# A change to a kernel

A Trainium2 kernel in raw Bass. Each change is traced through the code before it is run; then its result is given, and at the end why.

## The inputs

From the reference program:

~~~python
D_MODEL = 1024
BATCH = 1
SEQ = 256
DEPTH = 2
DEC_BATCH = 1
DEC_SEQ = 64
PAST_LEN = 512
CHUNK = 64
N_HEADS = 8
HEAD_DIM = 64
D_ATTN = N_HEADS * HEAD_DIM
IDX_HEADS = 8
IDX_DIM = 64
TOPK_MAX = 256
D_CONF = 512
CONF_WIDTH = 31
D_SC = 512
SC_WIDTH = 3
N_BRANCH = 3
D_BRANCH = 512
D_FF = 2816
N_EXPERTS = 8
TOP_K_EXPERTS = 2
D_FF_EXPERT = 1408
N_DENSE = (DEPTH + 1) // 2
N_MOE = DEPTH // 2
EPS = 1e-6
SPLIT_SIZES = (D_ATTN, HEAD_DIM, HEAD_DIM, IDX_HEADS * IDX_DIM, IDX_DIM, IDX_HEADS,
               2 * D_CONF, 3 * D_SC, N_BRANCH * D_MODEL)
D_IN = D_ATTN + 2 * HEAD_DIM + IDX_HEADS * IDX_DIM + IDX_DIM + IDX_HEADS + 2 * D_CONF + 3 * D_SC + N_BRANCH * D_MODEL
kernel_name = "streaming_hybrid_dsa_conformer_shortconv"
~~~

The reference program's inputs, by name, type and shape:

~~~text
x_prompt: float32 [1, 256, 1024]
x_sample: float32 [1, 64, 1024]
cache_k: float32 [2, 1, 512, 64]
cache_v: float32 [2, 1, 512, 64]
cache_idx_k: float32 [2, 1, 512, 64]
state_conv_conformer: float32 [2, 1, 30, 512]
state_conv_short: float32 [2, 1, 2, 512]
c_prompt: float32 [1, 1024]
c_sample: float32 [1, 1024]
w_ada: float32 [2, 1024, 6144]
b_ada: float32 [2, 6144]
g_norm_mix: float32 [2, 1024]
g_norm_ffn: float32 [2, 1024]
w_in: float32 [2, 1024, 6856]
w_dw_conf: float32 [2, 31, 512]
b_dw_conf: float32 [2, 512]
ln_conf_g: float32 [2, 512]
ln_conf_b: float32 [2, 512]
w_dw_short: float32 [2, 3, 512]
w_branch: float32 [2, 3, 512, 1024]
w_out: float32 [2, 1024, 1024]
w_ffn_in: float32 [1, 1024, 5632]
w_ffn_out: float32 [1, 2816, 1024]
w_router: float32 [1, 1024, 8]
b_router: float32 [1, 8]
w_exp_in: float32 [1, 8, 1024, 2816]
w_exp_out: float32 [1, 8, 1408, 1024]
g_final: float32 [1024]
~~~

## The kernel

This version passes the check below. Parts that the changes do not touch are left out, as marked.

~~~python
from contextlib import ExitStack
import numpy as np
import concourse.bass as bass
from concourse import mybir
F32 = mybir.dt.float32
F32R = mybir.dt.float32r
U32 = mybir.dt.uint32
I32 = mybir.dt.int32
ALU = mybir.AluOpType
ACT = mybir.ActivationFunctionType
AX = mybir.AxisListType.X
P = 128
D = 1024
DC = D // P
TP, TS = 256, 64
T = TP + TS
TW = T + TS
DEPTH = 2
# ... lines 19 to 21 left out
NH, HD = 8, 64
# ... lines 23 to 26 left out
BC = DB // P
CW, SW = 31, 3
DFF, DFE, NE = 2816, 1408, 8
FC, EC = DFF // P, DFE // P
# ... lines 31 to 48 left out
R_BADA, R_GMIX, R_GFFN, R_BDW, R_LNG, R_LNB, R_WSH, R_GFIN = 0, 48, 56, 64, 68, 72, 76, 88
NROWS = 96
SLOTS = 4
# ... lines 52 to 68 left out
NOUT = len(OUT_ROWS) - 1
NFFN = FC + 2 * NOUT
SPLIT = ([("glu", 0), ("glu", 1), ("qkv", 2), ("qkv", 4), ("qkv", 3), ("glu", 2), ("glu", 3), ("qkv", 5), ("qkv", 6)]
# ... lines 72 to 84 left out
ADA_AT_FFN = {1: (0, 10), 4: (0, 11), 7: (1, 0), 10: (1, 1), 13: (1, 2), 16: (1, 3), 19: (1, 4), 21: (1, 5)}
def plan():
    ring, pair, tmp, side = {}, {}, {}, {}
# ... lines 88 to 99 left out
    for l in range(DEPTH):
        for j in range(2):
            chunk("qkv", l, j)
            if j in ADA_AT_QKV[l]:
                ada(l, ADA_AT_QKV[l][j])
        for s, (stage, j) in enumerate(SPLIT[:NPROJ]):
            chunk(stage, l, j)
            if s in ADA_AT_SPLIT[l]:
                for h in range(2):
                    side[l, 2 * ADA_AT_SPLIT[l][s] + h] = len(side)
        for stage in ("short", "attn", "conf", "out"):
            for j in range(4):
# ... lines 112 to 118 stand in the diff
            for k in range(NFFN):
                if k < FC:
                    chunk("ffn", l, k)
                else:
                    ring["ffn", l, k] = n
                    n += 1
                if k in ADA_AT_FFN:
                    ada(*ADA_AT_FFN[k])
        else:
            for k in range(CPP):
                chunk("moe", l, k)
    return ring, pair, tmp, side
def build(nc, x_prompt, x_sample, cache_k, cache_v, cache_idx_k, state_conv_conformer, state_conv_short,
# ... lines 132 to 135 left out
    ring_no, pair_no, tmp_before, side_no = plan()
    with ExitStack() as ctx:
        def sb(name, shape, dt=F32):
            return ctx.enter_context(nc.sbuf_tensor(name, shape, dt))
        def sem(name):
            return ctx.enter_context(nc.semaphore(name))
        xT = sb("xT", [P, DC, T])
        tok = sb("tok", [P, 3 * D])
        loads = ctx.enter_context(ExitStack())
        ring = loads.enter_context(nc.sbuf_tensor("ring", [P, SLOTS, SLOT], F32))
        loads.close()
        ring_lo = sb("ring_lo", [P, SLOTS, SLOT], F32R)
# ... lines 148 to 151 left out
        tmp = early.enter_context(nc.sbuf_tensor("tmp", [P, 2, 2, T], F32))
# ... lines 153 to 157 left out
        rstd = sb("rstd", [P, T])
# ... lines 159 to 162 left out
        mods = sb("mods", [P, DEPTH, 48, 2])
        gain = sb("gain", [P, DEPTH, 2, DC, 2])
# ... lines 165 to 181 left out
        def mb(name, shape, dt=F32):
            return mixer.enter_context(nc.sbuf_tensor(name, shape, dt))
        loads = ctx.enter_context(ExitStack())
        hT = loads.enter_context(nc.sbuf_tensor("hT", [P, DC, T], F32))
# ... lines 186 to 209 left out
        h_hi = dense.enter_context(nc.sbuf_tensor("h_hi", [P, DC, T], F32R))
        h_lo = dense.enter_context(nc.sbuf_tensor("h_lo", [P, DC, T], F32R))
# ... lines 212 to 216 left out
        def eb(name, shape, dt=F32):
            return experts.enter_context(nc.sbuf_tensor(name, shape, dt))
# ... lines 219 to 267 left out
        def we_raw(k):
            u = k % MSLOTS
            return ring[:, u, :] if u < SLOTS else more[:, u - SLOTS, :]
        def we_lo(k):
            u = k % MSLOTS
            return ring_lo[:, u, :] if u < SLOTS else more_lo[:, u - SLOTS, :]
# ... lines 274 to 287 left out
        def ada_rows(l, k):
            buf = side[:, side_no[l, k] % SIDES, :] if (l, k) in side_no else ring[:, ring_no["ada", l, k] % SLOTS, :]
# ... lines 290 to 294 left out
        mmp = ctx.enter_context(nc.psum_tensor("mmp", [P, 4, 512], F32))
        lg = ctx.enter_context(nc.psum_tensor("lg", [P, 1024], F32))
        px = ctx.enter_context(nc.psum_tensor("px", [P, 512], F32))
        py = ctx.enter_context(nc.psum_tensor("py", [P, 512], F32))
        consts_ready = sem("consts_ready")
        w_full = [sem(f"w_full{i}") for i in range(SLOTS)]
        side_full = [sem(f"side_full{i}") for i in range(SIDES)]
        ada_done = sem("ada_done")
        e_full = [sem(f"e_full{i}") for i in range(MSLOTS)]
        chunk_done = sem("chunk_done")
        slot_free = [sem(f"slot_free{i}") for i in range(SLOTS)]
# ... lines 306 to 311 stand in the diff
        hT_lo_ready = sem("hT_lo_ready")
        half_done = sem("half_done")
        merged_hi_ready = sem("merged_hi_ready")
        merged_lo_ready = sem("merged_lo_ready")
        xg_split = sem("xg_split")
        hidT_split = sem("hidT_split")
        pair_evac = sem("pair_evac")
        tmp_ready = sem("tmp_ready")
        tmp_free = sem("tmp_free")
        c_loaded = sem("c_loaded")
# ... lines 322 to 331 left out
        x_ready = sem("x_ready")
# ... lines 333 to 335 left out
        xn_step = sem("xn_step")
        xn_ready = sem("xn_ready")
        h_ready = sem("h_ready")
# ... lines 339 to 413 left out
        def slot_view(slot, k, n):
            return ring[:, slot, 0:k * n].rearrange("p (k n) -> p k n", k=k)
# ... lines 416 to 447 left out
        def _(sp):
            def load(n, parts, it=None, fills=1):
                if it is not None:
                    sp.wait_ge(slot_free[n % SLOTS], it * fills + n // SLOTS)
                elif n >= SLOTS:
                    sp.wait_ge(slot_free[n % SLOTS], n // SLOTS)
                assert len(parts) == 2
                for dst, src in parts:
                    sp.dma_start(dst, src).then_inc(w_full[n % SLOTS], 16)
            def halves(v, src, k):
                return [(v[:, 0:k // 2], src[:, 0:k // 2]), (v[:, k // 2:k], src[:, k // 2:k])]
            def cols(n, src, c0, k=DC, width=2 * P):
# ... lines 460 to 491 left out
            for l in range(DEPTH):
# ... lines 493 to 543 left out
                else:
# ... lines 545 to 562 left out
                    for k in range(CPP):
                        if k < SLOTS:
                            sp.wait_ge(slot_free[k], (n0 - 1 - k) // SLOTS + 1)
                        elif k < MSLOTS:
                            sp.wait_ge(x_ready, DC // 2 * (2 * l + 2))
                        else:
                            sp.wait_ge(chunk_done, n0 + k - MSLOTS + 1)
# ... lines 570 to 575 left out
                    def pass_loads(p, is_last):
# ... lines 577 to 579 left out
                        for k in range(CPP):
                            sp.wait_ge(chunk_done, p * CPP + (n0 + k - MSLOTS + 1))
# ... lines 582 to 589 left out
        def _(pool):
# ... lines 591 to 603 left out
            for l in range(DEPTH):
                pool.wait_ge(cache_copied, 7)
                if l > 0:
                    pool.wait_ge(x_ready, DC // 2 * (2 * l + 1))
# ... lines 608 to 612 left out
                for stage, buf, op, os in (("glu", u_conf, UC_P, UC_S), ("cxs", u_short, US_P, US_S)):
                    for j in range(BC):
                        t = tmp_before[stage, l] + j
                        pool.wait_ge(tmp_ready, t + 1)
# ... lines 617 to 620 left out
                        nc.gpsimd.sem_inc(tmp_free, 1)
# ... lines 622 to 632 left out
            nc.gpsimd.sem_inc(y_free, 1)
            with pool.Fori(0, last) as p:
                pool.wait_ge(y_saved, p * 16 + 16)
                nc.gpsimd.sem_inc(y_free, 1)
            pool.wait_ge(xg_stored, 16 * 6)
            for c, (dst, landed) in enumerate(((x_tok, early_rows), (y_late, late_rows))):
                if c == 1:
                    pool.wait_ge(y_saved, last * 16 + 16)
                    nc.gpsimd.sem_inc(y_free, 1)
# ... lines 642 to 645 left out
        def _(pe):
# ... lines 647 to 650 left out
            def w_wait(n, it=None):
                if it is None:
                    pe.wait_ge(w_full[n % SLOTS], 32 * (n // SLOTS + 1))
                else:
                    pe.wait_ge(w_full[n % SLOTS], it * 32 + 32 * (n // SLOTS + 1))
            def pair_wait(q):
                if q >= 2:
                    pe.wait_ge(pair_evac, q - 1)
            def pair_chunk(stage, l, j, rhs, k=DC, blocks=((0, P), (P, P)), each=None, width=2 * P):
                n, q = ring_no[stage, l, j], pair_no[stage, l, j]
                w_wait(n)
                pair_wait(q)
                v = slot_view(n % SLOTS, k, width)
                for b, (c0, m) in enumerate(blocks):
                    for i in range(k):
                        if each is not None and b == 0:
                            each(i)
                        ins = nc.tensor.matmul(mmp[0:m, 2 * (q % 2) + b, 0:T], v[:, i, c0:c0 + m], rhs(i),
                                               start=(i == 0), stop=(i == k - 1))
                ins.then_inc(chunk_done, 1)
            def three(out, w_hi, w_lo, x_hi, x_lo, is_first, is_last):
                nc.tensor.matmul(out, w_hi, x_hi, start=is_first, stop=False)
                nc.tensor.matmul(out, w_hi, x_lo, start=False, stop=False)
                return nc.tensor.matmul(out, w_lo, x_hi, start=False, stop=is_last)
            def split_chunk(l, s, between, x_lo):
# ... lines 676 to 678 left out
                pair_wait(q)
                for r in range(2):
# ... lines 681 to 683 left out
                    hi, lo = [x.rearrange("p (k n) -> p k n", k=4)
# ... lines 685 to 695 left out
                    ins.then_inc((half_done, chunk_done)[r], 1)
            def ada_pair(l, m):
                g = ADA_PAIRS * l + m
                if g >= ADA_PAIRS + ADA_AHEAD:
                    pe.wait_ge(mods_added, g)
                elif g >= ADA_LATE:
                    pe.wait_ge(mods_added, g - 1)
                elif g >= ADA_FIRST:
                    pe.wait_ge(mods_added, g)
                elif g >= 3:
                    pe.wait_ge(mods_added, g - 2)
                sums = ada_sums(l, m)
                for h in range(2):
                    beside = (l, 2 * m + h) in side_no
                    if beside:
                        n = side_no[l, 2 * m + h]
                        pe.wait_ge(side_full[n % SIDES], 32 * (n // SIDES + 1))
                    else:
                        w_wait(ring_no["ada", l, 2 * m + h])
                    v = ada_rows(l, 2 * m + h)
                    for i in range(4):
                        for b in range(4):
                            ins = nc.tensor.matmul(sums[32 * b:32 * b + 32, :], c32[:, 4 * h + i, :],
                                                   v[:, i, P * b:P * (b + 1)], start=(h == 0 and i == 0),
                                                   stop=(h == 1 and i == 3))
                    ins.then_inc(ada_done if beside else chunk_done, 1)
# ... lines 722 to 732 left out
            def h_rhs(i):
                return hT[:, i, :]
            def h_each(k):
                return lambda i: pe.wait_ge(h_ready, DC * k + i + 1)
            batch = [0]
            def pro(trs):
# ... lines 739 to 742 left out
                for out, in_, k in trs(mmp[:, b % 4, :]):
# ... lines 744 to 777 left out
                                                      hraw[0:SH, l, 1, j * P:(j + 1) * P], ident[0:SH, 0:SH])
                    ins.then_inc(cache_tr, 1)
            pe.wait_ge(c_ready, 1)
            ada_pair(0, 0)
            norm_sums(0)
            for m in range(1, ADA_FIRST):
                ada_pair(0, m)
                ada_turn(0, m - 1)
            ada_turn(0, ADA_FIRST - 1)
            for l in range(DEPTH):
# ... lines 788 to 795 stand in the diff
                    if l == 0:
                        pe.wait_ge(cache_copied, 7)
                    pe.wait_ge(pair_evac, pair_no["qkv", l, 4] + 1)
                    for t in range(3):
                        bank = (lg[:, 0:512], lg[:, 512:1024], px)[t]
                        for dst, src, k in ((0, kT, P), (P, ikT, P), (2 * P, viwT, HD + NH)):
                            ins = nc.tensor.transpose(bank[:, dst:dst + k], src[0:k, t * P:(t + 1) * P],
                                                      ident[0:k, 0:k])
                        ins.then_inc(kv_tr, 1)
                def score_head(h):
                    s = slice(HD * (h % 2), HD * (h % 2) + HD)
# ... lines 807 to 811 left out
                    nc.tensor.matmul(py[:, P:P + TP], q[:, P:TP], ikT[s, 0:TP], start=True, stop=True)
                    qs = q[:, TP:TP + 2 * TS]
# ... lines 814 to 816 left out
                def state_transposes():
# ... lines 818 to 820 left out
                    for s, (buf, c0, w) in enumerate(((u_conf, UC_P + TP - CH, CH), (u_conf, UC_S + TS - CH, CH),
                                                      (u_short, US_P + TP - SH, SH), (u_short, US_S + TS - SH, SH))):
# ... lines 823 to 826 left out
                def logits(u):
                    g = NUNITS * l + u
                    pe.wait_ge(lm_done, g) if g else None
                    if u < 8:
                        t, p, keys = u // 4, u % 4, P * (u // 4 + 1)
                        for h in range(2):
                            s = slice(HD * h, HD * h + HD)
                            ins = nc.tensor.matmul(lg[:, h * 512:h * 512 + keys], qT[s, p, t * P:(t + 1) * P],
                                                   kT[s, 0:keys], start=True, stop=True)
                    else:
                        for h in range(2):
                            s = slice(HD * h, HD * h + HD)
                            for a, b in ((0, PAST), (PAST, NKS)):
                                ins = nc.tensor.matmul(lg[s, a:b], qT[s, u - 8, TP:T], kTs[s, l, a:b],
# ... lines 841 to 882 left out
                for s in range(NPROJ):
# ... lines 884 to 903 left out
                    if s in ADA_AT_SPLIT[l]:
                        ada_pair(l, ADA_AT_SPLIT[l][s])
                    if s == S_STATE:
                        state_transposes()
                for j in range(4):
# ... lines 909 to 912 left out
                    pair_chunk("short", l, j, lambda i: shortT[:, i, :], BC)
                for j in range(4):
                    if j == 0:
                        pe.wait_ge(conv_ready, l + 1)
                        group(px[:, 0:TP], [(ones[:], conv[:, c, 0:TP]) for c in range(BC)])
                        group(px[:, TP:T], [(ones[:], conv[:, c, UC_S - CH:UC_S - CH + TS])
                                            for c in range(BC)]).then_inc(ln_sum, 1)
                        pe.wait_ge(attn_copied, NUNITS * (l + 1))
                    if j == 1:
                        pe.wait_ge(ln_sq, l + 1)
                        group(py[:, 0:T], [(ones[:], hT[:, BC + c, :]) for c in range(BC)]).then_inc(ln_ss, 1)
                    pair_chunk("attn", l, j, lambda i: attnT[:, i, :], BC)
                for j in range(4):
                    pair_chunk("conf", l, j, lambda i: confT[:, i, :], BC,
                               each=(lambda i: pe.wait_ge(conf_ready, BC * l + i + 1)) if j == 0 else None)
                for j in range(4):
                    split_chunk(l, NPROJ + j, lambda: None, merged_lo)
                    if j >= 1:
                        norm_sums(2 * l + 1, (2 * j - 2, 2 * j - 1))
                norm_sums(2 * l + 1, (DC - 2, DC - 1))
                if l % 2 == 0:
                    def split_weights(k, rows, width):
# ... lines 935 to 941 stand in the diff
                            for b in range(2):
# ... lines 943 to 950 stand in the diff
                            h, r = (k - FC) // NOUT, (k - FC) % NOUT
                            r0, r1 = OUT_ROWS[r], OUT_ROWS[r + 1]
                            if k == FC:
                                pe.wait_ge(pair_evac, pair_no["ffn", l, FC - 1] + 1)
                            if k == FC + NOUT:
                                pe.wait_ge(mods_added, ADA_PAIRS + ADA_AHEAD)
                            hi, lo = split_weights(k, r1 - r0, 4 * P)
                            if h == 0:
                                pe.wait_ge(hid_ready, r1)
                            for f in range(r0, r1):
                                for b in range(4):
                                    c = slice(b * P, (b + 1) * P)
                                    ins = three(out_bank(h, b), hi[:, f - r0, c], lo[:, f - r0, c], hid_hi[:, f, :],
                                                hid_lo[:, f, :], f == 0, f == FC - 1)
                        ins.then_inc(chunk_done, 1)
                        if k - 1 in ADA_AT_FFN:
                            ada_turn(*ADA_AT_FFN[k - 1])
                        if k in ADA_AT_FFN:
                            ada_pair(*ADA_AT_FFN[k])
                else:
                    for c in range(DC):
                        pe.wait_ge(h_ready, DC * (2 * l + 1) + c + 1)
                    pe.wait_ge(router_loaded, 32)
                    for t in range(3):
                        m = P if t < 2 else TS
                        ts = slice(t * P, t * P + m)
                        ins = group(px[0:m, t * NE:(t + 1) * NE],
                                    [(hT[:, c, ts], wr[:, c, :]) for c in range(DC)] + [(ones[0:1, 0:m], br[0:1, :])])
                    ins.then_inc(rt_done, 1)
                    for b in range(6):
# ... lines 981 to 984 left out
                        for j in range(4):
                            ins = nc.tensor.transpose(mmp[0:m, b % 4, j * P:(j + 1) * P],
                                                      hT[:, 4 * g + j, t * P:t * P + m], ident[:])
# ... lines 988 to 1006 left out
                    base = NFFN
# ... lines 1008 to 1015 left out
                    def run_pass(p, is_last):
# ... lines 1017 to 1020 left out
                        def three(bank, x_hi, x_lo, w_hi, w_lo, is_first, is_last):
                            nc.tensor.matmul(bank, x_hi, w_hi, start=is_first, stop=False)
                            nc.tensor.matmul(bank, x_hi, w_lo, start=False, stop=False)
                            return nc.tensor.matmul(bank, x_lo, w_hi, start=False, stop=is_last)
                        pe.wait_ge(xg_split, p + 1)
                        k = 0
                        for g, w in enumerate(GW):
                            for role in range(2):
# ... lines 1029 to 1034 left out
                                for r in range(0, DC, 4):
                                    hi, lo = weights(k, 4, w)
# ... lines 1037 to 1039 left out
                                    ins.then_inc(chunk_done, 1)
# ... lines 1041 to 1045 left out
                        for f0, f1 in zip(OUT_AT, OUT_AT[1:]):
                            hi, lo = weights(k, f1 - f0, D)
# ... lines 1048 to 1054 left out
                            ins.then_inc(chunk_done, 1)
# ... lines 1056 to 1075 left out
            pe.wait_ge(h_ready, DC * 5)
# ... lines 1077 to 1086 left out
        def _(act):
            copy = nc.scalar.copy
# ... lines 1089 to 1107 left out
            def ada_evac(l, m):
                g = ADA_PAIRS * l + m
                for h in range(2):
                    if (l, 2 * m + h) in side_no:
                        act.wait_ge(ada_done, side_no[l, 2 * m + h] + 1)
                    else:
                        chunk_wait(ring_no["ada", l, 2 * m + h])
                if g >= 2:
                    act.wait_ge(mod_tr, g - 1)
                copy(modrow[:, g % 2, :], ada_sums(l, m)).then_inc(mod_copied, 1)
            def mods_bias(l, m):
                act.wait_ge(mod_tr, ADA_PAIRS * l + m + 1)
                for b in range(4):
                    j = 4 * m + b
                    ins = nc.scalar.activation(mods[:, l, j, :], ada_turned(l, m)[:, 32 * b:32 * b + 2], ACT.Identity,
                                               bias=vec[:, l, R_BADA + j:R_BADA + j + 1])
                ins.then_inc(mods_added, 1)
            def square(k, j):
                act.wait_ge(x_ready, DC // 2 * k + j + 1)
                c = slice(2 * j, 2 * j + 2)
                nc.scalar.activation(sq(k)[:, c, :], xT[:, c, :], ACT.Square).then_inc(sq_ready, 1)
            def norm_std(k):
                act.wait_ge(sum_ready, k + 1)
                nc.scalar.activation(std[:], py[:, 0:T], ACT.Sqrt, scale=1.0 / D,
                                     bias=eps[:, 0:1]).then_inc(std_ready, 1)
            def norm_scale(k, gain_of, shift_of):
                for c in range(DC):
                    act.wait_ge(xn_ready, DC * k + c + 1)
                    b = shift_of(c)
                    nc.scalar.activation(hT[:, c, 0:TP], hT[:, c, 0:TP], ACT.Identity, scale=gain_of(c),
                                         bias=0.0 if b is None else b).then_inc(h_ready, 1)
            def norm(k, gain_of, shift_of, pairs=range(DC // 2)):
                for j in pairs:
                    square(k, j)
                norm_std(k)
                norm_scale(k, gain_of, shift_of)
            def chunk_wait(n, split=False):
                act.wait_ge(chunk_done, n + 1)
                if not split:
                    act.sem_inc(slot_free[n % SLOTS], 1)
# ... lines 1148 to 1151 left out
            def to_tmp(stage, l, j, f0, f1, t, split=False):
                chunk_wait(ring_no[stage, l, j], split)
                if t >= 2:
                    act.wait_ge(tmp_free, t - 1)
                nc.scalar.activation(tmp[:, t % 2, 0, :], pair(stage, l, j, 0), f0)
                nc.scalar.activation(tmp[:, t % 2, 1, :], pair(stage, l, j, 1), f1).then_inc(tmp_ready, 1)
                act.wait_ge(tmp_ready, t + 1)
                act.sem_inc(pair_evac, 1)
            for l in range(DEPTH):
                def gain_of(which):
                    return lambda c: gain[:, l, which, c, 0:1]
                def shift_of(which):
                    return lambda c: mods[:, l, 24 * which + c, 0:1]
# ... lines 1165 to 1178 left out
                for c in range(DC):
                    act.wait_ge(h_ready, DC * 2 * l + c + 1)
                    copy(hT_hi[:, c, :], hT[:, c, :]).then_inc(hT_hi_ready, 1)
                for j, (dst, dst_s) in enumerate(((kT, kTs), (ikT, ikTs))):
                    chunk_wait(ring_no["qkv", l, j])
                    copy(dst[:, 0:T], pair("qkv", l, j, 0))
                    copy(dst[:, T:TW], pair("qkv", l, j, 0)[:, TP:T])
                    copy(dst_s[:, l, PAST:NKS], pair("qkv", l, j, 0)[:, TP:T]).then_inc(pair_evac, 1)
                def mix_high(s, r):
                    n = ring_no[(SPLIT[s][0], l, SPLIT[s][1])]
                    act.wait_ge(w_full[n % SLOTS], 32 * (n // SLOTS + 1))
                    if s >= 2 and r == 0:
                        act.wait_ge(half_done, NSPLIT * l + s - 1)
                    if s >= 2 and r == 1:
                        act.wait_ge(chunk_done, ring_no[(SPLIT[s - 2][0], l, SPLIT[s - 2][1])] + 1)
                    copy(mix_hi(l, s, r), mix_rows(ring, l, s, r)).then_inc(mix_hi_ready, 1)
# ... lines 1195 to 1199 left out
                def kv_copies():
                    if l:
                        act.wait_ge(stored, 16 * 10 * l)
                    for t in range(3):
                        act.wait_ge(kv_tr, 3 * l + t + 1)
                        bank = (lg[:, 0:512], lg[:, 512:1024], px)[t]
                        copy(kvtok[:, t, :], bank[:, 0:328]).then_inc(kv_copied, 1)
# ... lines 1207 to 1211 left out
                def relu_head(h):
# ... lines 1213 to 1217 left out
                    nc.scalar.activation(rel[:, h % 2, P + TP:960], lg[:, 0:NKS], ACT.Relu,
                                         scale=HD ** -0.5).then_inc(rel_ready, 1)
                def evac(stage, j):
# ... lines 1221 to 1224 left out
                    chunk_wait(ring_no[stage, l, j])
# ... lines 1226 to 1240 left out
                    ins.then_inc(pair_evac, 1)
                def state_copies():
                    for s, (w, dst) in enumerate(((CH, pconf), (CH, sconf), (SH, pshort), (SH, sshort))):
                        act.wait_ge(st_tr, 4 * l + s + 1)
                        bank = (lg[:, 0:512], lg[:, 512:1024], px, py)[s]
                        copy(st_out[0:w, s, :], bank[0:w, :]).then_inc(st_copied, 1)
                        act.wait_ge(st_copied, 4 * l + s + 1)
                        act.dma_start(dst[l, 0], st_out[0:w, s, :]).then_inc(stored, 16)
                def attn_copy(u):
# ... lines 1250 to 1254 left out
                    copy(dst, src).then_inc(attn_copied, 1)
# ... lines 1256 to 1312 left out
                for j in range(4):
                    if j < len(TICKS_SHORT):
                        unit_tick(TICKS_SHORT[j])
                    to_tmp("short", l, j, ACT.Copy, ACT.Copy, tmp_before["short", l] + j)
                for j in range(4):
                    if j == 0:
                        act.wait_ge(xc_ready, l + 1)
                        nc.scalar.activation(hT[:, BC:2 * BC, :], hT[:, 0:BC, :], ACT.Square).then_inc(ln_sq, 1)
                    to_tmp("attn", l, j, ACT.Copy, ACT.Copy, tmp_before["attn", l] + j)
                    if j == 0:
                        act.wait_ge(ln_ss, l + 1)
                        nc.scalar.activation(std[:], py[:, 0:T], ACT.Sqrt, scale=1.0 / DB,
                                             bias=eps[:, 0:1]).then_inc(ln_std, 1)
                act.wait_ge(ln_n, l + 1)
                for c in range(BC):
                    ins = nc.scalar.activation(confT[:, c, :], hT[:, c, :], ACT.Silu,
                                               scale=vec[:, l, R_LNG + c:R_LNG + c + 1],
                                               bias=vec[:, l, R_LNB + c:R_LNB + c + 1]).then_inc(conf_ready, 1)
                def high(k):
                    size = ffn_size(k)
                    n = ring_no["ffn", l, k]
                    act.wait_ge(w_full[n % SLOTS], 32 * (n // SLOTS + 1))
                    if k >= 2:
                        act.wait_ge(chunk_done, ring_no["ffn", l, k - 2] + 1)
                    copy(wd_hi[:, k % 2, 0:size], ring_flat(n, size)).then_inc(hi_ready, 1)
                def merged_high(j):
                    act.wait_ge(merged_ready, 4 * l + j + 1)
                    c = slice(2 * j, 2 * j + 2)
                    copy(hT_hi[:, c, :], merged[:, c, :]).then_inc(merged_hi_ready, 1)
                for stage in ("conf", "out"):
                    for j in range(4):
                        if stage == "out" and j < 2:
                            mix_high(NPROJ + 2 + j, 0)
                        if stage == "out" and j >= 1:
                            square(2 * l + 1, j - 1)
# ... lines 1348 to 1354 stand in the diff
                            merged_high(j - 1)
                        if stage == "conf" and 1 <= j < 3:
                            for r in range(2):
                                mix_high(NPROJ + j - 1, r)
# ... lines 1359 to 1365 stand in the diff
                        if k + 2 < NFFN:
                            high(k + 2)
                        if k in ADA_AT_FFN:
                            ada_evac(*ADA_AT_FFN[k])
                else:
                    norm(2 * l + 1, gain_of(1), shift_of(1), pairs=(3,))
                    act.wait_ge(stored, 16 * 10 * DEPTH)
                    for b in range(6):
                        t, g = b // 2, b % 2
                        m = P if t < 2 else TS
                        act.wait_ge(ht_tr, b + 1)
                        copy(x_tok[0:m, t, g * 512:(g + 1) * 512], mmp[0:m, b % 4, :]).then_inc(ht_copied, 1)
                    n0, base = ring_no["moe", l, 0], NFFN
                    def high(k, p=None):
# ... lines 1380 to 1383 left out
                        else:
                            act.wait_ge(e_full[k % MSLOTS], p * (32 * CPP // MSLOTS) + full)
                            act.wait_ge(chunk_done, p * CPP + (n0 + k - AHEAD + 1))
                        copy(we_hi(k)[:, 0:sizes[kk]], we_raw(k)[:, 0:sizes[kk]]).then_inc(hi_ready, 1)
                    def gathered():
                        copy(xg_hi[:], lg[:, :].rearrange("p (c s) -> p c s", c=DC)).then_inc(xg_ready, 1)
                    def hid_copy(b):
                        w = min(4, EC - 4 * b)
                        copy(hidT_hi[:, 4 * b:4 * b + w, :],
# ... lines 1393 to 1404 left out
                    act.sem_inc(y_evac, 1)
                    def run_pass(p, is_last):
                        for k in range(CPP):
                            act.wait_ge(chunk_done, p * CPP + (n0 + k + 1))
                            if k in (1, 5, 9):
                                g = k // 4
                                w = GW[g]
                                nc.scalar.activation(hid_tok[:, 512 * g:512 * g + w], mmp[:, 2 * (g % 2), 0:w],
# ... lines 1413 to 1437 left out
                    for t in range(3):
                        m = P if t < 2 else TS
                        nc.scalar.activation(x_tok[0:m, t, :], x_tok[0:m, t, :], ACT.Copy,
                                             scale=w_ab[0:m, 0, t:t + 1]).then_inc(early_scaled, 1)
# ... lines 1442 to 1451 left out
        def _(dve):
            V = nc.vector
            steps = [0]
            def link(ins):
                steps[0] += 1
                ins.then_inc(dve_step, 1)
                dve.wait_ge(dve_step, steps[0])
# ... lines 1459 to 1474 left out
            dve.sem_inc(x_ready, DC // 2)
# ... lines 1476 to 1491 left out
            def mods_add(l, m):
# ... lines 1493 to 1497 left out
                dve.sem_inc(mods_added, 1)
# ... lines 1499 to 1503 left out
            def norm_stats(k):
                dve.wait_ge(std_ready, k + 1)
                link(V.reciprocal(rstd[:], std[:]))
            def norm_apply(k):
                for c in range(DC + 1):
                    if c < DC:
                        V.tensor_tensor(hT[:, c, :], xT[:, c, :], rstd[:], ALU.mult).then_inc(xn_step, 1)
                    if c > 0:
                        dve.wait_ge(xn_step, DC * k + c)
                        j, cols = c - 1, hT[:, c - 1, TP:T]
# ... lines 1514 to 1518 left out
                        ins.then_inc(xn_ready, 1)
            def norm(k):
                norm_stats(k)
                norm_apply(k)
# ... lines 1523 to 1525 left out
            for l in range(DEPTH):
# ... lines 1527 to 1532 left out
                def mix_low(s, r):
                    dve.wait_ge(mix_hi_ready, 2 * (NSPLIT * l + s) + r + 1)
                    V.tensor_tensor(mix_rows(ring_lo, l, s, r), mix_rows(ring, l, s, r),
                                    mix_hi(l, s, r).bitcast(F32), ALU.subtract).then_inc(mix_lo_ready, 1)
                def hT_lows(cs):
                    dve.wait_ge(chunk_done, ring_no["qkv", l, 1] + 1)
                    for c in cs:
                        dve.wait_ge(hT_hi_ready, DC * l + c + 1)
                        V.tensor_tensor(hT_lo[:, c, :], hT[:, c, :], hT_hi[:, c, :].bitcast(F32),
                                        ALU.subtract).then_inc(hT_lo_ready, 1)
# ... lines 1543 to 1590 left out
                def short_gate():
                    dve.wait_ge(pair_evac, pair_no["bgate", l, 1] + 1)
# ... lines 1593 to 1595 left out
                    dve.sem_inc(short_ready, 1)
# ... lines 1597 to 1613 left out
                def unit(u, count):
# ... lines 1615 to 1630 left out
                    if u < 8:
                        link(V.reciprocal(prec[:], psums[:]))
                        v3 = prob[:, 0:2 * keys].rearrange("p (h k) -> p h k", h=2)
                        V.tensor_tensor(v3, v3, prec[:].unsqueeze(2).broadcast_to([P, 2, keys]),
                                        ALU.mult).then_inc(prob_ready, 1)
                    else:
                        link(V.reciprocal(prec[:, 0:1], psums[:, 0:1]))
                        V.tensor_scalar(prob[:], prob[:], prec[:, 0:1], None, ALU.mult).then_inc(prob_ready, 1)
# ... lines 1639 to 1672 left out
                def merge(stage, j, gate0, is_first):
                    t = tmp_before[stage, l] + j
                    dve.wait_ge(tmp_ready, t + 1)
# ... lines 1676 to 1678 left out
                    if is_first:
                        V.tensor_tensor(dst, both, g_ap, ALU.mult).then_inc(tmp_free, 1)
                        dve.wait_ge(tmp_free, t + 1)
                    else:
                        link(V.tensor_tensor(both, both, g_ap, ALU.mult))
                        V.tensor_tensor(dst, dst, both, ALU.add).then_inc(tmp_free, 1)
                        dve.wait_ge(tmp_free, t + 1)
                dve.wait_ge(tmp_free, tmp_before["short", l])
                for j in range(4):
                    conv_taps(len(taps) if j == 3 else TAPS_SHORT)
                    if j == 3:
                        dve.sem_inc(conv_ready, 1)
                    merge("short", j, 2 * DC, True)
                for j in range(4):
                    if j == 0:
                        dve.wait_ge(ln_sum, l + 1)
                        link(V.tensor_scalar(mean[:], px[:, 0:T], 1.0 / DB, None, ALU.mult))
                        for src, ts in segs(conv, 0, UC_S - CH):
                            ins = V.tensor_tensor(hT[:, 0:BC, ts], src, bcast(mean[:, ts], BC, ts.stop - ts.start),
                                                  ALU.subtract)
                            link(ins)
                        dve.sem_inc(xc_ready, 1)
                    merge("attn", j, 0, False)
                    if j == 0:
                        dve.wait_ge(ln_std, l + 1)
                        link(V.reciprocal(rstd[:], std[:]))
                        V.tensor_tensor(hT[:, 0:BC, :], hT[:, 0:BC, :], bcast(rstd[:], BC, T),
                                        ALU.mult).then_inc(ln_n, 1)
                def merged_low(j):
                    dve.wait_ge(merged_hi_ready, 4 * l + j + 1)
                    c = slice(2 * j, 2 * j + 2)
                    V.tensor_tensor(merged_lo[:, c, :], merged[:, c, :], hT_hi[:, c, :].bitcast(F32),
                                    ALU.subtract).then_inc(merged_lo_ready, 1)
                for j in range(4):
                    merge("conf", j, DC, False)
                    dve.sem_inc(merged_ready, 1)
# ... lines 1715 to 1720 left out
                def add_to_x(j, src, which):
                    for s, ts in enumerate((slice(0, TP), slice(TP, T))):
                        ins = V.scalar_tensor_tensor(xT[:, j, ts], src[:, ts], mods[:, l, 24 * which + 16 + j, s:s + 1],
                                                     xT[:, j, ts], ALU.mult, ALU.add)
                    return ins
                def low(k):
                    n = ring_no["ffn", l, k]
                    size = ffn_size(k)
                    dve.wait_ge(hi_ready, k + 1)
                    V.tensor_tensor(wd_lo[:, k % 2, 0:size], ring[:, n % SLOTS, 0:size],
                                    wd_hi[:, k % 2, 0:size].bitcast(F32), ALU.subtract).then_inc(lo_ready, 1)
                    dve.wait_ge(lo_ready, k + 1)
                    dve.sem_inc(slot_free[n % SLOTS], 1)
                dve.wait_ge(mods_added, (ADA_LATE, DEPTH * ADA_PAIRS)[l])
                gains(l, 1)
                for j in range(4):
                    if j < 2:
                        for r in range(2):
                            mix_low(NPROJ + 2 + j, r)
                    if j == 3 and l % 2 == 0:
# ... lines 1741 to 1758 stand in the diff
                            dve.wait_ge(tmp_ready, t + 1)
                            V.tensor_tensor(hidf[:, k % 2, :], tmp[:, t % 2, 0, :], tmp[:, t % 2, 1, :],
                                            ALU.mult).then_inc(tmp_free, 1)
                            dve.wait_ge(tmp_free, t + 1)
                            V.tensor_copy(hid_hi[:, k, :], hidf[:, k % 2, :]).then_inc(hid_step, 1)
                            dve.wait_ge(hid_step, k + 1)
                            V.tensor_tensor(hid_lo[:, k, :], hidf[:, k % 2, :], hid_hi[:, k, :].bitcast(F32),
                                            ALU.subtract).then_inc(hid_ready, 1)
                        elif (k - FC) % NOUT == NOUT - 1:
                            h = (k - FC) // NOUT
                            dve.wait_ge(chunk_done, ring_no["ffn", l, k] + 1)
                            for b in range(4):
                                ins = add_to_x(4 * h + b, out_bank(h, b), 1)
                                if b % 2:
                                    link(ins)
                                    dve.sem_inc(x_ready, 1)
                        if k + 2 < NFFN:
                            low(k + 2)
                        if k - 2 in ADA_AT_FFN:
                            mods_add(*ADA_AT_FFN[k - 2])
                    gains(1, 0)
                else:
                    norm(2 * l + 1)
# ... lines 1782 to 1788 left out
                    link(V.tensor_scalar(pass_no, no, -(NE - 1.0), None, ALU.add))
                    link(V.tensor_scalar(pass_k, no, NE - 1.5, None, ALU.is_lt))
                    link(V.tensor_tensor(pass_k, pass_k, no, ALU.mult))
# ... lines 1792 to 1804 left out
                    V.tensor_tensor(member, chosen[:, 0], chosen[:, 1], ALU.add).then_inc(member_ready, 1)
                    V.tensor_tensor(gap, top_t[:, :, 1], top_t[:, :, 0], ALU.subtract).then_inc(gap_ready, 1)
# ... lines 1807 to 1809 left out
                    link(V.scalar_tensor_tensor(row_0, rank[:, :, 0:1], 1.0, member[:, :, 0:1], ALU.add, ALU.mult))
                    link(V.tensor_scalar(row_0, row_0, -1.0, None, ALU.add))
# ... lines 1812 to 1838 left out
                    dve.sem_inc(passes_ready, 1)
                    n0, base = ring_no["moe", l, 0], NFFN
                    def low(k, p=None):
# ... lines 1842 to 1844 left out
                        V.tensor_tensor(we_lo(k)[:, 0:size], we_raw(k)[:, 0:size], we_hi(k)[:, 0:size].bitcast(F32),
                                        ALU.subtract).then_inc(lo_ready, 1)
                    def low_gathered(count):
                        dve.wait_ge(xg_ready, count)
                        V.tensor_tensor(xg_lo[:], lg[:, :].rearrange("p (c s) -> p c s", c=DC), xg_hi[:].bitcast(F32),
                                        ALU.subtract).then_inc(xg_split, 1)
                    def low_hid(b, count):
                        w = min(4, EC - 4 * b)
                        dve.wait_ge(hidT_ready, count)
                        V.tensor_tensor(hidT_lo[:, 4 * b:4 * b + w, :],
                                        (px, py, px)[b][:, 0:w * P].rearrange("p (f s) -> p f s", f=w),
                                        hidT_hi[:, 4 * b:4 * b + w, :].bitcast(F32),
                                        ALU.subtract).then_inc(hidT_split, 1)
# ... lines 1858 to 1871 left out
                    dve.sem_inc(ab_ready, 1)
                    last = dve.value_load(pass_i[0:1, NP:NP + 1], min_val=NE - 1, max_val=NP - 1)
                    def run_pass(p, is_last):
                        for k in range(CPP):
                            if k in (3, 7, 11):
                                g = k // 4
                                dve.wait_ge(chunk_done, p * CPP + (n0 + k + 1))
                                dve.wait_ge(silu_ready, p * 3 + (g + 1))
                                h = hid_tok[:, 512 * g:512 * g + GW[g]]
                                V.tensor_tensor(h, h, mmp[:, 2 * (g % 2) + 1, 0:GW[g]], ALU.mult).then_inc(hg_ready, 1)
# ... lines 1882 to 1894 left out
                    for t in range(3):
                        m = P if t < 2 else TS
                        dve.wait_ge(early_scaled, t + 1)
                        V.scalar_tensor_tensor(y_late[0:m, t, :], y_late[0:m, t, :], w_ab[0:m, 1, t:t + 1],
                                               x_tok[0:m, t, :], ALU.mult, ALU.add).then_inc(rows_summed, 1)
                    for c in range(DC):
                        dve.wait_ge(sum_tr, c + 1)
                        ins = add_to_x(c, sum_bank(c)[:, 0:T], 1)
                        if c % 2:
                            link(ins)
                            dve.sem_inc(x_ready, 1)
            norm(4)
            for b in range(6):
# ... lines 1908 to 1910 left out
                V.tensor_copy(x_tok[0:m, t, g * 512:(g + 1) * 512], mmp[0:m, b % 4, :]).then_inc(y_copied, 1)
# ... lines 1912 to 1934 left out
~~~

## The check

Each version is built for the chip and then run in the instruction-level simulator with its race detector on. The run must end, and the outputs must be finite and agree with the reference within bounds. A version can fail by a data race, a semaphore race, a deadlock, NaN or inf, wrong values, a read of memory that it has not written, or a refusal by the build. The simulator fills memory that was never written with NaN and refuses most reads of bytes that still belong to an earlier tile.

## Change 1, to the kernel above

~~~diff
--- before.py
+++ after.py
@@ -112,7 +112,7 @@
                 chunk(stage, l, j)
         for stage in ("glu", "cxs", "short", "attn", "conf", "out"):
             tmp[stage, l] = t
-            t += 4
+            t += 4 if stage != "out" else 3
         if l % 2 == 0:
             tmp["ffn_in", l] = t
             t += FC
@@ -306,6 +306,7 @@
         hi_ready = sem("hi_ready")
         lo_ready = sem("lo_ready")
         hl_ready = sem("hl_ready")
+        hh_ready = sem("hh_ready")
         mix_hi_ready = sem("mix_hi_ready")
         mix_lo_ready = sem("mix_lo_ready")
         hT_hi_ready = sem("hT_hi_ready")
@@ -788,8 +789,17 @@
                 if l:
                     pe.wait_ge(x_ready, DC // 2 * 2 * l + 3)
                     norm_sums(2 * l)
-                pair_chunk("qkv", l, 0, h_rhs, blocks=((0, P),), width=P, each=h_each(2 * l))
-                pair_chunk("qkv", l, 1, h_rhs, blocks=((0, P),), width=P)
+                for j in range(2):
+                    w_wait(ring_no["qkv", l, j])
+                    pair_wait(pair_no["qkv", l, j])
+                for i in range(DC):
+                    pe.wait_ge(h_ready, DC * 2 * l + i + 1)
+                    for j in range(2):
+                        ins = nc.tensor.matmul(mmp[:, 2 * (pair_no["qkv", l, j] % 2), 0:T],
+                                               slot_view(ring_no["qkv", l, j] % SLOTS, DC, P)[:, i, :], hT[:, i, :],
+                                               start=(i == 0), stop=(i == DC - 1))
+                        if i == DC - 1:
+                            ins.then_inc(chunk_done, 1)
                 ada_pair(l, ADA_AT_QKV[l][1])
                 def kv_transposes():
                     pe.wait_ge(mods_added, ADA_PAIRS * l + ADA_AT_QKV[l][1] + 1)
@@ -935,7 +945,21 @@
                         pe.wait_ge(lo_ready, k + 1)
                         return [w[:, k % 2, 0:rows * width].rearrange("p (k n) -> p k n", k=rows)
                                 for w in (wd_hi, wd_lo)]
-                    for k in range(NFFN):
+                    firsts = [split_weights(k, DC, 2 * P) for k in range(2)]
+                    for k in range(2):
+                        pair_wait(pair_no["ffn", l, k])
+                    for i in range(DC):
+                        pe.wait_ge(hl_ready, i + 1)
+                        for k in range(2):
+                            hi, lo = firsts[k]
+                            for b in range(2):
+                                c = slice(b * P, (b + 1) * P)
+                                ins = three(mmp[:, 2 * (pair_no["ffn", l, k] % 2) + b, 0:T], hi[:, i, c], lo[:, i, c],
+                                            h_hi[:, i, :], h_lo[:, i, :], i == 0, i == DC - 1)
+                            if i == DC - 1:
+                                ins.then_inc(chunk_done, 1)
+                    ada_pair(*ADA_AT_FFN[1])
+                    for k in range(2, NFFN):
                         if k < FC:
                             hi, lo = split_weights(k, DC, 2 * P)
                             pair_wait(pair_no["ffn", l, k])
@@ -943,8 +967,6 @@
                                 out = mmp[:, 2 * (pair_no["ffn", l, k] % 2) + b, 0:T]
                                 c = slice(b * P, (b + 1) * P)
                                 for i in range(DC):
-                                    if k == 0 and b == 0:
-                                        pe.wait_ge(hl_ready, i + 1)
                                     ins = three(out, hi[:, i, c], lo[:, i, c], h_hi[:, i, :], h_lo[:, i, :], i == 0,
                                                 i == DC - 1)
                         else:
@@ -1348,7 +1370,8 @@
                         if stage == "out" and j == 3 and l % 2 == 0:
                             high(0)
                             high(1)
-                        to_tmp(stage, l, j, ACT.Copy, ACT.Copy, tmp_before[stage, l] + j)
+                        if stage == "conf" or j < 3:
+                            to_tmp(stage, l, j, ACT.Copy, ACT.Copy, tmp_before[stage, l] + j)
                         if stage == "out" and j < 2:
                             mix_high(NPROJ + 2 + j, 1)
                         if stage == "conf" and j >= 1:
@@ -1359,7 +1382,14 @@
                         if stage == "conf" and j == 3:
                             merged_high(3)
                 if l % 2 == 0:
-                    norm(2 * l + 1, gain_of(1), shift_of(1), pairs=(3,))
+                    square(2 * l + 1, 3)
+                    norm_std(2 * l + 1)
+                    for c in range(DC):
+                        act.wait_ge(xn_ready, DC * (2 * l + 1) + c + 1)
+                        nc.scalar.activation(hT[:, c, 0:TP], hT[:, c, 0:TP], ACT.Identity, scale=gain_of(1)(c),
+                                             bias=shift_of(1)(c)).then_inc(h_ready, 1)
+                        act.wait_ge(h_ready, DC * (2 * l + 1) + c + 1)
+                        copy(h_hi[:, c, :], hT[:, c, :]).then_inc(hh_ready, 1)
                     for k in range(NFFN):
                         if k < FC:
                             to_tmp("ffn", l, k, ACT.Silu, ACT.Copy, tmp_before["ffn_in", l] + k, split=True)
@@ -1741,18 +1771,36 @@
                         low(0)
                         low(1)
                     t = tmp_before["out", l] + j
-                    dve.wait_ge(tmp_ready, t + 1)
-                    add_to_x(2 * j, tmp[:, t % 2, 0, :], 0)
-                    add_to_x(2 * j + 1, tmp[:, t % 2, 1, :], 0).then_inc(tmp_free, 1)
-                    dve.wait_ge(tmp_free, t + 1)
-                    dve.sem_inc(x_ready, 1)
+                    if j < 3:
+                        dve.wait_ge(tmp_ready, t + 1)
+                        add_to_x(2 * j, tmp[:, t % 2, 0, :], 0)
+                        add_to_x(2 * j + 1, tmp[:, t % 2, 1, :], 0).then_inc(tmp_free, 1)
+                        dve.wait_ge(tmp_free, t + 1)
+                        dve.sem_inc(x_ready, 1)
+                q = pair_no["out", l, 3]
+                dve.wait_ge(pair_evac, q)
+                dve.wait_ge(chunk_done, ring_no["out", l, 3] + 1)
+                for b in range(2):
+                    ins = add_to_x(6 + b, mmp[:, 2 * (q % 2) + b, 0:T], 0)
+                link(ins)
+                dve.sem_inc(x_ready, 1)
+                dve.sem_inc(pair_evac, 1)
+                dve.sem_inc(slot_free[ring_no["out", l, 3] % SLOTS], 1)
                 if l % 2 == 0:
-                    norm(2 * l + 1)
-                    for c in range(DC):
-                        dve.wait_ge(h_ready, DC * (2 * l + 1) + c + 1)
-                        link(V.tensor_copy(h_hi[:, c, :], hT[:, c, :]))
-                        V.tensor_tensor(h_lo[:, c, :], hT[:, c, :], h_hi[:, c, :].bitcast(F32),
-                                        ALU.subtract).then_inc(hl_ready, 1)
+                    norm_stats(2 * l + 1)
+                    n1 = DC * (2 * l + 1)
+                    for c in range(DC + 2):
+                        if c < DC:
+                            V.tensor_tensor(hT[:, c, :], xT[:, c, :], rstd[:], ALU.mult).then_inc(xn_step, 1)
+                        if 0 < c <= DC:
+                            dve.wait_ge(xn_step, n1 + c)
+                            cols = hT[:, c - 1, TP:T]
+                            V.tensor_scalar(cols, cols, gain[:, l, 1, c - 1, 1:2], mods[:, l, 23 + c, 1:2],
+                                            ALU.mult, ALU.add).then_inc(xn_ready, 1)
+                        if c > 1:
+                            dve.wait_ge(hh_ready, c - 1)
+                            V.tensor_tensor(h_lo[:, c - 2, :], hT[:, c - 2, :], h_hi[:, c - 2, :].bitcast(F32),
+                                            ALU.subtract).then_inc(hl_ready, 1)
                     for k in range(NFFN):
                         if k < FC:
                             t = tmp_before["ffn_in", l] + k
~~~

### Trace

1. Hunks in order.
 - `plan`: `tmp["out", l]` takes 3 turns, not 4.
 - New semaphore `hh_ready`.
 - PE qkv: chunks 0 and 1 are interleaved over `i`, in `mmp` banks 0 and 2.
 - PE ffn: chunks 0 and 1 are interleaved over `i`, in all four `mmp` banks; `ada_pair` for k=1 is moved out and the loop starts at 2.
 - The `hl_ready` wait leaves the general loop.
 - ACT: no `to_tmp` for out 3.
 - ACT: the norm of layer 0 is inlined and writes `h_hi`.
 - DVE: out 3 is added straight from PSUM, with increments of `x_ready`, `pair_evac`, `slot_free`; the norm loop is inlined with `h_lo` two columns behind.

2. Do the `tmp` turns still agree? Let out start at t0. Turns t0, t0+1, t0+2 are produced by ACT for j=0..2 and freed by DVE under `if j < 3`. Then `ffn_in` starts at t0+3. Its first `to_tmp` waits `tmp_free >= t0+2`, so out 1, the last user of that parity, is freed. Users printed take their turn from `tmp_before`, layer 1 included; the counts match.

3. qkv, layer 0: pairs 0 and 1, so banks 0 and 2. Each trip waits `h_ready >= i+1` and issues one matmul per bank; `start` is at i=0 and `stop` at i=7. The groups lie in different banks, so one group's `first_mm` clears nothing of the other, by the Trainium skill's PSUM page. At i=7 chunk 0 increments `chunk_done` first, then chunk 1, in ring order. Matmuls complete in program order, per the TensorE page. Both `w_wait`s precede any compute, but two adjacent ring numbers occupy two of four slots, and neither load needs the other chunk done.

4. Can chunk 1 now hit its bank too early? It formerly began after `h_ready` 8; now after 1. In layer 1, `h_ready` 17 follows `norm_stats`, which needs the sum over all of x, so DVE has finished reading the ffn output banks, and `pair_wait` covers the ffn pairs. In layer 0 the prologue's `pro` cycles `mmp[:, b % 4, :]`; its evacuation waits are among lines left out. Chunk 0 already entered bank 0 on `h_ready` 1, yet that alone does not prove bank 2. No printed line shows a conflict; this remains a modest uncertainty.

5. Out 3 on DVE. With q its pair, DVE waits `pair_evac >= q` and `chunk_done` for out 3. The second covers PE's writes to banks 2*(q%2)+b, since `split_chunk` increments `chunk_done` on its last half. `add_to_x` reads `mmp` as its only PSUM input, beside `xT` in SBUF and a pointer scalar, which is legal. `link(ins)` follows the last of four instructions with disjoint outputs before `x_ready` rises.

6. Could `pair_evac` be met by the wrong increment? Value q comes only from ACT's pairs 0..q-1, and DVE waits for it before raising to q+1. ACT's next increment is for ffn 0 after its `chunk_done`. PE reaches that only after `pair_wait` of ffn 1, pair q+2, which needs `pair_evac >= q+1`. So DVE's increment always precedes ACT's. In layer 1 the expert-stage transposes into `mmp` use `hT` after the h_ready waits of the router, which follow the DVE add.

7. `slot_free` for out 3: the old ACT increment is gone with `to_tmp`, and DVE gives exactly one. The previous increment of that slot was consumed by SP before loading out 3, and the next needs the new load. No two are unordered. The layer 1 wait `(n0 - 1 - k) // SLOTS + 1` still sees the full count.

8. Waits lost with ACT's `to_tmp` of out 3: `chunk_done`, `tmp_free`, `tmp_ready`. ACT issues `high(0)` and `high(1)` ahead of it, as earlier. Its next act is `square(2 * l + 1, 3)`, which waits the fourth `x_ready` of that norm, raised after DVE saw `chunk_done`. The order against PE's last mixer reads is regained there, also for layer 1's expert weights.

9. The ffn norm, l=0, n1=8. DVE c=0: multiply column 0. c=1: multiply 1, wait `xn_step` 9, scale column 0, `xn_ready` 9. c=2: multiply 2, scale 1, wait `hh_ready` 1, write `h_lo` 0. ACT for c=0 needs only `xn_ready` 9, so no cycle. A middle trip c=5: scale column 4, `h_lo` 3 after `hh_ready` 4. c=8: scale column 7, `h_lo` 6. c=9: only `h_lo` 7 after `hh_ready` 8. `mods[:, l, 23 + c]` equals 24 + (c-1), the shift ACT uses; gain column 1 is the sample's, as in `add_to_x`.

10. Is every byte of `h_hi` and `h_lo` ordered? ACT copies column c after `xn_ready` (DVE's half) and after its own `h_ready` wait (ACT's half). DVE subtracts after `hh_ready`, hence also after both halves of `hT`. PE waits `hl_ready`, which implies `hh_ready`. Only layer 0 uses `hh_ready`, so counts from zero suffice. `h_hi` may alias mixer memory; its first ACT write follows `xn_ready`, hence out 3's `chunk_done` and DVE's own accesses.

11. PE ffn: `split_weights` for k=0 and 1 names `wd_hi`/`wd_lo` halves 0 and 1, both filled by `high(0..1)` and `low(0..1)` before any ffn work. `high(2)` waits `chunk_done` of ffn 0, so half 0 is not overwritten early. Each of four banks has its own group; trips i=0, i=4, i=7 give flags start, neither, stop. `chunk_done` rises for k=0 then k=1, then the ada pair in ring position; `ada_turn` for it is still met at k=2.

12. Deadlock through DVE order? `low(0)` and `low(1)` need slots freed by out 0 and out 1, which ACT handles earlier. Out 3's add depends on neither ffn chunk.

13. Forecast: it should pass. The riskiest new access is DVE's read of out 3 from `mmp`, closed by `dve.wait_ge(chunk_done, ring_no["out", l, 3] + 1)` and, against PE's reuse, by `pair_wait` on `pair_evac`. The remaining doubt is bank 2 in the prologue, whose lines are left out.

Verdict before the run: it passes the check (chance of passing: 83 in 100).

### Result

The version passed the check. It also gave the right result on a Trainium2 chip.

## Why change 1 passed

A near version deadlocked:

~~~text
DeadlockException: Deadlock detected!
simulate(): machine quiescent with 47 timeline(s) still parked — deadlock:
  core 0 I-12019: parked on SemWait { wait: SyncWait { sync_type: semaphore, id: 124, ant_name: Some("hi_ready"), wait_mode: sem_ge_imm, wait_value: Some(3), wait_reg: None }, receive_overhead_ns: 7 }
  core 0 I-1291: parked on SemWait { wait: SyncWait { sync_type: semaphore, id: 152, ant_name: Some("x_ready"), wait_mode: sem_ge_imm, wait_value: Some(12), wait_reg: None }, receive_overhead_ns: 35 }
[cut]
~~~

From that version to this one:

~~~diff
--- before.py
+++ after.py
@@ -1786,4 +1786,5 @@
                 dve.sem_inc(x_ready, 1)
                 dve.sem_inc(pair_evac, 1)
+                dve.sem_inc(slot_free[ring_no["out", l, 3] % SLOTS], 1)
                 if l % 2 == 0:
                     norm_stats(2 * l + 1)
~~~

The change could most easily have broken at the ring slot of out 3. Its `to_tmp` also ran `chunk_wait`, which did `act.sem_inc(slot_free[n % SLOTS], 1)`; with that call skipped, ACT no longer hands the slot back. The line that keeps it right is `dve.sem_inc(slot_free[ring_no["out", l, 3] % SLOTS], 1)`, placed after DVE has waited for out 3's `chunk_done`.

The near version lacks only that line. After out 3 the ring takes ffn 0, ffn 1, the two ada chunks of `ADA_AT_FFN` key 1 (`ada_pair` looks up `ring_no["ada", l, 2 * m + h]` for both values of h) and then ffn 2, so with four slots the second ada chunk reuses out 3's slot. (The body of `chunk` and `ada` is not printed; this order is likely.) SP's `sp.wait_ge(slot_free[n % SLOTS], n // SLOTS)` then stays one short for that ada chunk, the load of ffn 2 queued behind it is never issued, and ACT's `high(2)` stays on `w_full`. The message fits: I-12019 is parked on `hi_ready` 3, likely DVE's `low(2)` with `dve.wait_ge(hi_ready, k + 1)`. I-1291, on `x_ready` 12, is likely Pool's layer 1 wait, since `DC // 2 * (2 * l + 1)` is 12; it waits for the ffn result.

The deciding rule comes from the code: each ring load needs one release of its slot's previous use. The pass covers both the simulator and the chip.

The trace in hindsight. The forecast was right. Step 7 decided it: the ACT increment was gone with `to_tmp`, and DVE gives exactly one in its place. Step 12 followed the slots of out 0 and out 1 to ffn 0 and ffn 1 but did not carry out 3's slot on to its next user, the second ada chunk after ffn 1, the load at which the near version stuck. Step 13 named the PSUM read as the riskiest access; the near run shows the slot release to be at least as exposed. Step 6 is inexact for layer 1: one of the q increments of `pair_evac` is then DVE's own, for out 3 of layer 0, though the order it argues still holds. Step 4 rested on left-out prologue lines for bank 2; the simulator found no conflict there, and the chip gave the right result.

To carry over. When a chunk's consumer moves to another engine and its helper call is dropped, list every semaphore the helper raised, here `pair_evac`, `tmp_ready` and `slot_free`, and follow each to the later wait it feeds, such as the load that reuses the ring slot.
